# A change to a kernel

A Trainium2 kernel in raw Bass. Each change is traced through the code before it is run; then its result is given, and at the end why.

## The inputs

From the reference program:

~~~python
D_MODEL = 1024
BATCH = 1
SEQ = 512
DEPTH = 2
GRID_W = 64
CTX_LEN = 256
N_MIXERS = 2
N_LAYERS_A = (DEPTH + N_MIXERS - 1) // N_MIXERS
N_LAYERS_B = DEPTH // N_MIXERS
N_MOD = 6
NORM_EPS = 1e-6
CHUNK = 128
GMLP_WIDTH = 2 * D_MODEL
GMLP_GROUP_CH = 128
GMLP_GROUPS = GMLP_WIDTH // GMLP_GROUP_CH
LN_EPS = 1e-5
RWKV_HEAD = 64
RWKV_HEADS = D_MODEL // RWKV_HEAD
DECAY_LORA = 64
AAA_LORA = 64
GATE_LORA = 160
GN_EPS = 64e-5
N_DIR = 2
N_GROUPS = 4
EXPERTS_PER_GROUP = 8
N_EXPERTS = N_GROUPS * EXPERTS_PER_GROUP
EXPERT_HIDDEN = 512
TOP_K = 2
MOE_BLOCK = 128
HEAD_DIM = 64
BLOCK = 128
A_HEADS = 8
A_KV_HEADS = 2
A_WINDOW = 128
B_HEADS = 8
B_CONFIGS = ((128, 1), (512, 4), (2048, 16))
NUM_BUCKETS = 32
MAX_DISTANCE = 2048
C_HEADS = 16
C_Q_RANK = 256
C_KV_RANK = 128
C_NOPE = 64
C_ROPE = 32
C_V = 64
ROPE_THETA = 10000.0
EPS = 1e-6
A_WIDTH = A_HEADS * HEAD_DIM
A_KV_WIDTH = A_KV_HEADS * HEAD_DIM
B_WIDTH = B_HEADS * HEAD_DIM
AB_WIDTH = A_WIDTH + B_WIDTH
def setup_inputs(seed=0):
    out = dict(first_inputs(seed))
    for name, value in second_inputs(seed + 1).items():
        if name != "x":
            out[name + "_2"] = value
    return out
def setup_inputs(seed=0):
    import zlib
    import numpy as np
    out = dict(_drawn_inputs(seed))
    spreads = {}
    factors = {'ga_b_in': 4.689,
     'ga_ln_g': 3.171,
     'ga_ln_b': 8.0,
     'ga_b_out': 4.057,
     'rw_w1': 6.46,
     'rw_w2': 7.443,
     'rw_a1': 2.755,
     'rw_k_k': 2.849,
     'rw_ln_g': 2.81,
     'rw_ln_b': 8.0,
     'moe_b_grp': 4.407,
     'moe_b_exp': 7.235,
     'norm_w_2': 8.0,
     'ab_sinks_2': 8.0,
     'c_q_norm_2': 8.0,
     'c_kv_norm_2': 8.0,
     'final_norm_2': 2.817}
    for name, (base, spread) in spreads.items():
        noise = np.random.default_rng([zlib.crc32(name.encode()), seed]).standard_normal(out[name].shape)
        drawn = base * np.exp(spread * noise) if base else spread * noise
        out[name] = jnp.asarray(drawn.astype(out[name].dtype))
    for name, factor in factors.items():
        out[name] = (out[name] * factor).astype(out[name].dtype)
    return out
~~~

## The kernel

This version passes the check below. Parts that the changes do not touch are left out, as marked.

~~~python
from contextlib import ExitStack, contextmanager
import numpy as np
import concourse.bass as bass
from concourse import mybir
P = 128
F32 = mybir.dt.float32
I32 = mybir.dt.int32
U32 = mybir.dt.uint32
ALU = mybir.AluOpType
ACT = mybir.ActivationFunctionType
AX = mybir.AxisListType.X
D = 1024
KD = D // P
T = 512
TC = 256
NT = T // P
NTA = (T + TC) // P
TA = T + TC
# ... lines 19 to 24 left out
def signals(nc, names, soft=None):
    soft = soft or {}
    with ExitStack() as held:
        sems = [soft[n] if n in soft else held.enter_context(nc.semaphore(n)) for n in names.split()]
# ... lines 29 to 32 left out
            def _(sp):
                for s in hard:
                    sp.sem_clear(s)
            if len(hard) < len(sems):
                @block.gpsimd
                def _(pool):
                    pool.dma_reset()
                    for n in names.split():
                        if n in soft:
                            pool.sem_clear(soft[n])
# ... lines 43 to 53 left out
    return bass.AP(tensor=ap.tensor, offset=ap.offset + offset, ap=[[0, parts], [1, n]])
def side_by_side(parts):
    where, cols, at = {}, [], 0
# ... lines 57 to 63 left out
    return side_by_side({"ident": i == j, "before": i < j, "ones": np.ones((P, P)), "iota": np.tile(np.arange(32), (P, 1))})
def scan_constants():
    i, j = np.meshgrid(np.arange(P), np.arange(P), indexing="ij")
    at, to = np.meshgrid(np.arange(P) % CHUNK, np.arange(CHUNK), indexing="ij")
# ... lines 68 to 70 left out
        "scan_keep": np.tile((np.arange(TA) % CHUNK != 0), (P, 1)),
# ... lines 72 to 81 left out
CHUNK = 64
# ... lines 83 to 86 left out
SCAN_WHERE, SCAN_CONST = scan_constants()
# ... lines 88 to 90 left out
        sb = lambda name, shape, dt=F32: held.enter_context(nc.sbuf_tensor(name, shape, dt))
        self.x = sb("x_tokens", [P, NTA, D])
        self.const = sb("const_cols", [P, CONST.shape[1]])
        self.ps = held.enter_context(nc.psum_tensor("banks", [P, 8, HALF], F32))
# ... lines 95 to 98 left out
    def c(self, name, parts=P):
        at, n = WHERE[name]
        return self.const[0:parts, at:at + n]
# ... lines 102 to 106 left out
            def _(sp):
                sp.dma_start(core.x[:, 0:NT, :], ins["x"].rearrange("a (t p) d -> p (a t) d", p=P)).then_inc(loaded, 16)
                sp.dma_start(core.x[:, NT:NTA, :], ins["ctx"].rearrange("a (t p) d -> p (a t) d", p=P)).then_inc(loaded, 16)
                sp.dma_start(core.const[:, :], ins["const"]).then_inc(loaded, 16)
                sp.wait_ge(loaded, 48)
# ... lines 112 to 117 left out
        sb = lambda name, shape, dt=F32: held.enter_context(nc.sbuf_tensor(name, shape, dt))
# ... lines 119 to 124 left out
        c_in, silu_done, c_turned, c_ready, cleared, bias_in, w0, w1, w2, w_used, product, taken, chain_s, scaled, stored = sems
# ... lines 126 to 199 left out
def norm_turn(core, tiles, gains, shifts, eps, hT, keep=None, then_load=None):
# ... lines 201 to 208 left out
        sb = lambda name, shape, dt=F32: held.enter_context(nc.sbuf_tensor(f"{name}_{tag}", shape, dt))
        spread = sb("spread_rows", [P, len(srcs), D])
# ... lines 211 to 215 left out
        spread_in, squared, rooted, rstd_ready, scaled, h_ready, turned, moved_low, moved_high, kept0, kept1, chain_s, act_s = sems
# ... lines 217 to 219 left out
            def _(sp):
                for k, (ap, at) in enumerate(srcs):
                    sp.dma_start(spread[:, k, :], rows(ap, at, D)).then_inc(spread_in, 16)
                if then_load is not None:
                    sp.wait_ge(h_ready, n)
                    then_load(sp)
                if keep is not None:
                    sp.wait_ge(kept[0], 16 * ((n + 1) // 2))
                    sp.wait_ge(kept[1], 16 * (n // 2))
# ... lines 229 to 294 left out
def gmlp(core, hT):
# ... lines 296 to 302 left out
    with ExitStack() as held:
        sb = lambda name, shape, dt=F32: held.enter_context(nc.sbuf_tensor(name, shape, dt))
# ... lines 305 to 346 left out
            def _(pool):
                with nc.allow_non_contiguous_dma(reason="2048 bias values, one by one"):
                    pool.dma_start(b_u[:, :], ins["ga_b_in"][0, 0:W].rearrange("(k p) -> p k", p=P)).then_inc(cols_in, 16)
# ... lines 350 to 439 left out
        with nc.Block() as block:
# ... lines 441 to 453 left out
            def _(dve):
                chain = Chain(dve, chain_s)
# ... lines 456 to 495 left out
E = 32
# ... lines 497 to 501 left out
def moe(core, layer, nt):
# ... lines 503 to 505 left out
    with ExitStack() as held:
        sb = lambda name, shape, dt=F32: held.enter_context(nc.sbuf_tensor(f"{name}_{layer}", shape, dt))
# ... lines 508 to 514 left out
        index = sb("cell_index", [P, nb, 2], I32)
# ... lines 516 to 537 left out
        sb = lambda name, shape, dt=F32: held.enter_context(nc.sbuf_tensor(f"{name}_{layer}", shape, dt))
# ... lines 539 to 589 left out
            def _(act):
                act.wait_ge(shifted, 1)
                act.activation(grp[:, 3, :, :], grp[:, 0, :, :], ACT.Exp).then_inc(exp_done, 1)
                act.wait_ge(second, 1)
                act.activation(m[:, 7, :], m[:, 6, :], ACT.Exp).then_inc(exp2_done, 1)
# ... lines 595 to 661 left out
            def _(pool):
                pool.wait_ge(cells_set, 16)
                pool.wait_ge(entry_in, 16)
                pool.wait_ge(cells_ready, 1)
                for c in range(2):
                    for t in range(nt):
                        pool.indirect_dma_start(cells, bass.IndirectOffsetOnAxis(ap=cell[:, c, t:t + 1], axis=0),
                                                entry[:, c, t, :], None).then_inc(scattered, 16)
                pool.wait_ge(scattered, 16 * 2 * nt)
def experts(core, layer, nb, h_rows, y_rows, index, wg, wu, wd, gate_src, up_src, down_src, gate_in, up_in, down_in):
    nc = core.nc
    ps = core.ps
    X_LOW, X_HIGH, G, U, H, Y = 0, 1, 2, 3, 4, 5
    with ExitStack() as held:
        sb = lambda name, shape, dt=F32: held.enter_context(nc.sbuf_tensor(f"{name}_{layer}", shape, dt))
# ... lines 677 to 698 left out
            def _(sp):
                with sp.Fori(0, E // 2 - 1) as i:
                    for r in range(2):
                        sp.wait_ge(g_sum, 2 * i + (r + 1))
                        sp.dma_start(wg[:, r, :, :], gate_src[bass.ds(2 * i + (r + 2), 1)].rearrange("a p k f -> p (a k) f")).then_inc(gate_in[r], 16)
                        sp.wait_ge(u_sum, 2 * i + (r + 1))
                        sp.dma_start(wu[:, r, :, :], up_src[bass.ds(2 * i + (r + 2), 1)].rearrange("a p k f -> p (a k) f")).then_inc(up_in[r], 16)
                        sp.wait_ge(y_sum, 2 * i + (r + 1))
                        sp.dma_start(wd[:, r, :, :], down_src[bass.ds(2 * i + (r + 2), 1)].rearrange("a p k f -> p (a k) f")).then_inc(down_in[r], 16)
# ... lines 708 to 818 left out
    nc, ps = core.nc, core.ps
    with ExitStack() as held:
        sb = lambda name, shape, dt=F32: held.enter_context(nc.sbuf_tensor(f"{name}_b{layer}", shape, dt))
# ... lines 822 to 836 left out
                        def _(sp):
                            e = sp.value_load(beyond[0:1, bass.ds(b + 1, 1)], min_val=0, max_val=E - 1)
                            sp.dma_start(wg[:, 0, :, :], gate_src[bass.ds(e, 1)].rearrange("a p k f -> p (a k) f")).then_inc(w_in, 16)
                            sp.dma_start(wu[:, 0, :, :], up_src[bass.ds(e, 1)].rearrange("a p k f -> p (a k) f")).then_inc(w_in, 16)
                            sp.dma_start(wd[:, 0, :, :], down_src[bass.ds(e, 1)].rearrange("a p k f -> p (a k) f")).then_inc(w_in, 16)
                        @block.gpsimd
                        def _(pool):
                            pool.tensor_copy(lanes[:, :], index[:, bass.ds(b + E, 1), :].rearrange("p a c -> p (a c)")).then_inc(lanes_set, 1)
                            pool.wait_ge(lanes_set, 1)
                            pool.indirect_dma_start(xs[:, :], None, h_rows, bass.IndirectOffsetOnAxis(ap=lanes[:, 0:1].bitcast(U32), axis=0)).then_inc(x_in, 16)
                            pool.wait_ge(y_ready, 2)
                            pool.indirect_dma_start(y_rows, bass.IndirectOffsetOnAxis(ap=lanes[:, 1:2].bitcast(U32), axis=0), ys[:, :], None).then_inc(y_out, 16)
                            pool.wait_ge(y_out, 16)
# ... lines 850 to 871 left out
                        def _(act):
                            act.wait_ge(gu_sum, 1)
                            act.activation(sg[:, :], ps[:, 2, :], ACT.Silu).then_inc(silu_done, 1)
# ... lines 875 to 890 left out
        sb = lambda name, shape, dt=F32: held.enter_context(nc.sbuf_tensor(f"{name}_{layer}", shape, dt))
# ... lines 892 to 898 left out
            def _(sp):
                for st in range(2):
                    ap, at = mod_row(core, layer, st, 5)
                    sp.dma_start(gt[:, st, :], rows(ap, at, D)).then_inc(gate_rows_in, 16)
                for t in range(nt):
                    if t >= 2:
                        sp.wait_ge(y_added, t - 1)
                    sp.dma_start(y[:, t % 2, :, :], y_rows[0:2 * tl, :].rearrange("(c t p) d -> t p c d", c=2, p=P)[t]).then_inc(y_in[t % 2], 16)
# ... lines 907 to 917 left out
DIRS = 2
# ... lines 919 to 922 left out
CHUNKS = TA // CHUNK
LEVELS = 6
PARAMS = ("mu0", "mu1", "mu2", "mu3", "mu4", "mu5", "w0_0", "w0_1", "a0_0", "a0_1", "k_k", "k_a", "r_k", "one_less_k_a")
SQRT_E = float(np.exp(-0.5))
# ... lines 927 to 940 left out
def run(steps):
    for _ in steps:
        pass
def rwkv(core, layer):
    nc, ins = core.nc, core.ins
    with ExitStack() as held:
        sb = lambda name, shape, dt=F32: held.enter_context(nc.sbuf_tensor(name, shape, dt))
        dram = lambda name, shape: nc.dram_tensor(name, shape, F32, kind="Internal").ap()
        r_dram, k_dram = dram("r_channels", [KD, P, TA]), dram("k_channels", [KD, P, TA])
        v_dram, y_dram = dram("v_rows", [TA, D]), dram("y_rows_rwkv", [T, D])
        x_parked = dram("x_parked", [T, D])
        params = sb("channel_params", [P, len(PARAMS), KD])
# ... lines 953 to 963 left out
def projections(core, hT, params, tw, ta, tg, tg2, r_dram, k_dram, v_dram, x_parked):
    nc, ins = core.nc, core.ins
    ps = core.ps
    HT2 = TA // 2
    with ExitStack() as held:
        sb = lambda name, shape, dt=F32: held.enter_context(nc.sbuf_tensor(name, shape, dt))
# ... lines 970 to 977 left out
        params_in, small_in, w_in0, w_in1, xx_ready, mix_ready, lora_sum, lora_done, product, moved, st0, st1, st2, st3, chain_s, x_stored = s
# ... lines 979 to 984 left out
        with nc.Block() as block:
            @block.gpsimd
            def _(pool):
                with nc.allow_non_contiguous_dma(reason="vectors laid out by channel on partitions"):
                    col = lambda ap: ap.rearrange("a (k p) -> p a k", p=P)
# ... lines 990 to 1091 left out
def recurrence(core, params, tw, ta, bonus, r_dram, k_dram, v_dram, y_dram):
    nc, ins = core.nc, core.ins
    with ExitStack() as held:
        sb = lambda name, shape, dt=F32: held.enter_context(nc.sbuf_tensor(name, shape, dt))
        con = sb("scan_masks", [P, SCAN_CONST.shape[1]])
        sets = [{
            "AR": sb(f"a_and_r{q}", [P, DIRS, NTA, 2, P]),
            "B": sb(f"b_scaled{q}", [P, DIRS, TA]), "K": sb(f"k_scaled{q}", [P, DIRS, TA]),
            "V": sb(f"v_tokens_two_heads{q}", [P, NTA, P]),
            "E": sb(f"exp_whole{q}", [P, DIRS, CHUNKS]),
# ... lines 1102 to 1107 left out
        c_ = lambda name, n=1: con[:, SCAN_WHERE[name][0]:SCAN_WHERE[name][0] + n * SCAN_WHERE[name][1]]
# ... lines 1109 to 1111 left out
                def _(sp):
                    sp.dma_start(con[:, :], ins["scan_const"]).then_inc(const_in, 16)
                    sp.wait_ge(const_in, 16)
# ... lines 1115 to 1117 left out
        prepare = Prepare(core, held, c_, params, tw, ta, bonus, r_dram, k_dram, v_dram)
        def two_heads(c, q, nxt, prev):
            if nxt is not None:
                prepare.begin(nxt, sets[1 - q])
            scan = Scan(core, prev, outs[1 - q], state, y_tokens, y_dram) if prev is not None else None
            chunks(core, c_, {**sets[q], "kept": outs[q]}, scratch, scan, prepare if nxt is not None else None)
# ... lines 1124 to 1146 stand in the diff
        self.c, self.to = c, to
    def use(self, sems):
        self.s = dict(zip(self.SIGNALS.split(), sems))
    def alone(self):
        with signals(self.core.nc, self.SIGNALS) as sems:
            self.use(sems)
            with self.core.nc.Block() as block:
                @block.sync
                def _(sp):
                    self.load(sp)
                @block.tensor
                def _(pe):
                    run(self.on_tensor(pe))
                @block.scalar
                def _(act):
                    run(self.on_scalar(act))
# ... lines 1163 to 1174 stand in the diff
        s, ps, H2 = self.s, self.core.ps, TA // 2
        pe.wait_ge(s["lora_in"], 32)
        for n, (w, src) in enumerate(((self.w2, self.tw), (self.a2, self.ta))):
            for z in range(DIRS):
                part = slice(z * LORA, (z + 1) * LORA)
                if n or z:
                    pe.wait_ge(s["sig_done"], 2 * (2 * n + z))
                for half in range(2):
                    pe.matmul(ps[:, 2 + 4 * half, 0:H2], w[part, :], src[part, half * H2:(half + 1) * H2], start=True, stop=True).then_inc(s["lora_sum"], 1)
# ... lines 1184 to 1192 stand in the diff
            last = pe.matmul(ps[:, 7, 2 * t:2 * t + 2], self.kk2[:, t * P:(t + 1) * P], self.c_("head_pick"), start=True, stop=True)
        last.then_inc(s["bonus_sum"], 1)
# ... lines 1195 to 1201 stand in the diff
                    act.wait_ge(s["lora_sum"], 4 * n + 2 * z + half + 1)
# ... lines 1203 to 1306 stand in the diff
    ORDER = [CTX + LAT, CTX[::-1] + LAT[::-1]]
    NC = len(CTX)
    ROW = [slice(0, 64), slice(64, 128)]
    def __init__(self, core, c, b, S, y_tokens, y_dram):
        self.core, self.c, self.b, self.S, self.y_tokens, self.y_dram = core, c, b, S, y_tokens, y_dram
    def use(self, sems):
        self.s = dict(zip(self.SIGNALS.split(), sems))
    def alone(self):
        with signals(self.core.nc, self.SIGNALS) as sems:
# ... lines 1316 to 1318 left out
                def _(sp):
                    self.store(sp)
                @block.tensor
                def _(pe):
                    run(self.on_tensor(pe))
                @block.scalar
                def _(act):
                    self.on_scalar(act)
                @block.vector
                def _(dve):
                    run(self.on_vector(dve))
    def store(self, sp):
        sp.wait_ge(self.s["y_moved"], 1)
        sp.dma_start(self.y_dram.rearrange("(t p) d -> p t d", p=P)[:, :, bass.ds(self.c * P, P)], self.y_tokens[:, :, :]).then_inc(self.s["y_stored"], 16)
        sp.wait_ge(self.s["y_stored"], 16)
    def on_tensor(self, pe):
        s, ps, b, S, NC, row = self.s, self.core.ps, self.b, self.S, self.NC, self.ROW
        for j in range(CHUNKS):
            if j:
                pe.wait_ge(s["state"], DIRS * j)
# ... lines 1339 to 1346 left out
            if j >= NC:
                if j > NC:
                    pe.wait_ge(s["y_added"], DIRS * (j - NC))
# ... lines 1350 to 1360 left out
    def on_vector(self, dve):
        s, ps, b, S, NC = self.s, self.core.ps, self.b, self.S, self.NC
        dve.memset(S[:, :, :, :], 0.0).then_inc(s["state_set"], 1)
        for j in range(CHUNKS):
# ... lines 1365 to 1368 left out
                    dve.scalar_tensor_tensor(S[:, z, (j + 1) % 2, :], ps[:, 3, z * CHUNK:(z + 1) * CHUNK], b["E"][:, z, ch:ch + 1], b["G"][:, z, ch, :],
                                             ALU.mult, ALU.add).then_inc(s["state"], 1)
            if j >= NC:
                dve.wait_ge(s["read"], j - NC + 1)
                if j > NC:
                    dve.wait_ge(s["y_added"], DIRS * (j - NC))
# ... lines 1375 to 1379 left out
    def on_scalar(self, act):
        act.wait_ge(self.s["y_turned"], 1)
        act.activation(self.y_tokens[:, :, :].rearrange("p t c -> p (t c)"), self.core.ps[:, 3, :], ACT.Copy).then_inc(self.s["y_moved"], 1)
def chunk_scratch(sb):
    two = lambda name, shape: [sb(f"{name}{h}", shape) for h in range(2)]
    LR, MR = two("l_and_rb", [P, 4, 2, CHUNK]), two("m_and_rk", [P, 4, 2, CHUNK])
# ... lines 1386 to 1391 left out
def chunks(core, c_, b, scratch, scan, prepare):
    nc, ps = core.nc, core.ps
    PAIRS = [(4, 5), (0, 1), (2, 3)]
    out = b["kept"]
    with ExitStack() as held:
# ... lines 1397 to 1404 left out
        s = held.enter_context(signals(nc, "products by_dve by_act by_pool dve_chain pool_chain" + (" " + Scan.SIGNALS if scan else "")
                                       + (" " + Prepare.SIGNALS if prepare else "")))
        products, by_dve, by_act, by_pool, chain_s, pool_s = s[:6]
        rest = 6
        if scan:
            rest += len(Scan.SIGNALS.split())
            scan.use(s[6:rest])
# ... lines 1412 to 1417 stand in the diff
        by_dir = lambda ap: ap.rearrange("p (z t) c -> p z t c", z=DIRS)
        both = lambda name, n, w: c_(name, n).rearrange("p (z c) -> p z c", z=DIRS)[:, :, 0:w].unsqueeze(2).to_broadcast([P, DIRS, 2, w])
        fours = lambda ap, w=CHUNK: ap.rearrange("p (u c) -> p u c", c=w)
        with nc.Block() as block:
            @block.sync
            def _(sp):
                if prepare:
                    prepare.load(sp)
                if scan:
                    scan.store(sp)
            @block.tensor
            def _(pe):
                ahead = prepare.on_tensor(pe) if prepare else nothing
                behind = scan.on_tensor(pe) if scan else nothing
                for rnd, pair in enumerate(PAIRS):
# ... lines 1433 to 1436 left out
                    wait = lambda sem, order, name, back=0: pe.wait_ge(sem, order.of(name, rnd - back)) if rnd >= back else None
                    ar = 2 if lat else 1
# ... lines 1439 to 1470 left out
                    for n in lv:
# ... lines 1472 to 1482 left out
                        for h in range(2):
# ... lines 1484 to 1487 left out
                                        pe.matmul(ps[row[cc], 4 * h, u * CHUNK:(u + 1) * CHUNK], XX[h][row[cc], 1, u, :], Z[h][row[cc], u, :], start=True, stop=True)
                            for u in range(4):
                                for cc in range(2):
# ... lines 1491 to 1497 stand in the diff
                            next(ahead, None)
                    if rnd == 2 and prepare:
                        if scan:
                            pe.wait_ge(scan.s["y_added"], DIRS * 2 * NT)
# ... lines 1502 to 1508 stand in the diff
                    for h in range(2):
                        wait(by_dve, DVE, f"XX{LEVELS - 1}_{h}")
# ... lines 1511 to 1548 left out
                run(ahead)
                run(behind)
            @block.vector
            def _(dve):
                do = Chain(dve, chain_s)
# ... lines 1554 to 1559 stand in the diff
                    for h in range(2):
                        dve.wait_ge(products, PE.of("P1", rnd))
                        DVE.mark(dve.tensor_tensor(by_dir(LR[h][:, :, :, :].rearrange("p u a c -> p u (a c)")[:, :, 0:wide]),
                                                   by_dir(fours(ps[:, 4 * h, :], P)[:, :, 0:wide]), both("lt0", 4, wide), ALU.mult), by_dve, f"LR_{h}")
                    for h in range(2):
                        dve.wait_ge(products, PE.of("XA", rnd))
                        DVE.mark(dve.tensor_tensor(by_dir(XX[h][:, 0, :, :]), by_dir(fours(ps[:, 4 * h + 1, 0:4 * CHUNK])), both("x0", 2, CHUNK), ALU.mult),
                                 by_dve, f"XA_{h}")
                    for h in range(2):
                        dve.wait_ge(products, PE.of("P2", rnd))
                        DVE.mark(dve.tensor_tensor(by_dir(MR[h][:, :, :, :].rearrange("p u a c -> p u (a c)")[:, :, 0:wide]),
                                                   by_dir(fours(ps[:, 4 * h + 2, :], P)[:, :, 0:wide]), both("lt0", 4, wide), ALU.mult), by_dve, f"MR_{h}")
                    for n in lv:
                        for h in range(2):
                            dve.wait_ge(products, PE.of(f"XX{n}_{h}", rnd))
# ... lines 1575 to 1584 stand in the diff
                            for z in range(DIRS):
                                at = out["Q"][:, z, pair[0] * P:(pair[1] + 1) * P].rearrange("p (t a c) -> p t a c", a=2, c=CHUNK)[:, :, cc, :]
                                dve.tensor_tensor(at, fours(ps[:, 4 * cc, 2 * z * CHUNK:(2 * z + 2) * CHUNK]),
                                                  b["AR"][:, z, pair[0]:pair[1] + 1, 1, inner[cc]], ALU.add)
                        at = slice(2 * pair[0] + cc, 2 * pair[1] + cc + 1, 2)
# ... lines 1590 to 1593 left out
                    dve.wait_ge(products, PE.of("F", rnd))
# ... lines 1595 to 1603 left out
            def _(act):
                copy = lambda dst, src: act.activation(dst, src, ACT.Copy)
                ahead = prepare.on_scalar(act) if prepare else nothing
                for rnd, pair in enumerate(PAIRS):
                    need = lambda name: act.wait_ge(products, PE.of(name, rnd))
# ... lines 1609 to 1616 left out
                        ACTS.mark(copy(AM[h][:, :, 1, :], fours(ps[:, 4 * h + 2, 0:4 * CHUNK])), by_act, f"MV_{h}")
                    for n in lv:
# ... lines 1619 to 1632 stand in the diff
                    need("YC")
                    if pair[0] < NT:
                        for cc in range(2):
                            at = out["Y"][:, pair[0] * P:(pair[1] + 1) * P].rearrange("p (t a c) -> p t a c", a=2, c=CHUNK)[:, :, cc, :]
                            last = copy(at, fours(ps[:, 4 * cc + 1, 0:2 * CHUNK]))
                        ACTS.mark(last, by_act, "YC")
# ... lines 1639 to 1650 stand in the diff
                    for h in range(2):
                        L = by_dir(LR[h][:, :, 0, :])
                        pool.wait_ge(by_dve, DVE.of(f"LR_{h}", rnd))
                        POOL.mark(pool.tensor_tensor(by_dir(LQ[h][:, 1, :, :]), L, quarters(1), ALU.mult), by_pool, f"LQ1_{h}")
                        do(pool.tensor_tensor(by_dir(XX[h][:, 1, :, :]), L, quarters(0), ALU.mult))
                        pool.wait_ge(by_dve, DVE.of(f"XA_{h}", rnd))
                        xx = XX[h][:, :, :, :].rearrange("p a u c -> p (a u) c")
                        POOL.mark(pool.tensor_tensor(xx, xx, ident, ALU.add), by_pool, f"XX0_{h}")
                    for n in lv[1:]:
                        for h in range(2):
# ... lines 1661 to 1666 stand in the diff
    with ExitStack() as held:
        sb = lambda name, shape, dt=F32: held.enter_context(nc.sbuf_tensor(name, shape, dt))
# ... lines 1669 to 1671 left out
        spread = sb("head_gain_bias", [P, 3, D])
# ... lines 1673 to 1681 left out
        with nc.Block() as block:
            @block.sync
            def _(sp):
                for n, (ap, at) in enumerate(((ins["rw_ln_g"], 0), (ins["rw_ln_b"], 0), mod_row(core, layer, 0, 2))):
                    sp.dma_start(spread[:, n, :], rows(ap, at, D)).then_inc(small_in, 16)
# ... lines 1687 to 1778 left out
A_HEADS, B_HEADS, C_HEADS = 8, 8, 16
# ... lines 1780 to 1804 left out
def norm_in_place(core, gain, dst=None):
# ... lines 1806 to 1808 left out
        sb = lambda name, shape, dt=F32: held.enter_context(nc.sbuf_tensor(f"{name}_{tag}", shape, dt))
# ... lines 1810 to 1816 left out
            def _(sp):
                sp.dma_start(g[:, :], rows(*gain, D)).then_inc(gain_in, 16)
                if dst is not None:
                    for t in range(NT):
                        sp.wait_ge(x_ready, t + 1)
                        sp.dma_start(dst[t * P:(t + 1) * P, :], core.x[:, t, :]).then_inc(stored, 16)
                    sp.wait_ge(stored, 16 * NT)
            @block.scalar
            def _(act):
                do = Chain(act, act_s)
                for t in range(NT):
                    do(act.activation(junk[:, :], core.x[:, t, :], ACT.Square, accum_out=ss[:, t:t + 1]))
                act.sem_inc(squared, 1)
                act.wait_ge(rooted, 1)
                act.activation(ss[:, :], ss[:, :], ACT.Sqrt).then_inc(root_ready, 1)
# ... lines 1832 to 1842 left out
def attention(core, tag, units, w, w_out, w_in):
    nc, ps = core.nc, core.ps
    n = len(units)
    with ExitStack() as held:
        sb = lambda name, shape, dt=F32: held.enter_context(nc.sbuf_tensor(f"{name}_{tag}", shape, dt))
# ... lines 1848 to 1854 left out
        with nc.Block() as block:
            @block.sync
            def _(sp):
                sp.dma_start(w[:, :, :], w_out.rearrange("(k p) n -> p k n", p=P)).then_inc(w_in, 16)
# ... lines 1859 to 1884 left out
            def _(dve):
                do = Chain(dve, chain_s)
                for i in range(n + 4):
                    if i < n:
                        _, _, bias, scale, _, sink, _ = units[i]
# ... lines 1890 to 1925 left out
    nc, ps = core.nc, core.ps
    with ExitStack() as held:
        sb = lambda name, shape, dt=F32: held.enter_context(nc.sbuf_tensor(f"{name}_{tag}", shape, dt))
# ... lines 1929 to 1956 left out
            def _(act):
                for t in range(NT):
                    if t >= 2:
                        act.wait_ge(out_sum, 2 * (t - 1))
                    act.wait_ge(turned, 2 * t + 2)
                    act.activation(oT[:, t % 2, 4:8, :].rearrange("p k c -> p (k c)"), ps[:, 1, :], ACT.Copy).then_inc(high, 1)
# ... lines 1963 to 1983 left out
def window_layer(core):
    nc, ins, ps = core.nc, core.ins, core.ps
    with ExitStack() as held:
        sb = lambda name, shape, dt=F32: held.enter_context(nc.sbuf_tensor(name, shape, dt))
# ... lines 1988 to 1991 left out
        bias = sb("bias_tables", [P, 2, A_HEADS, T])
# ... lines 1993 to 2015 left out
    nc, ins, ps = core.nc, core.ins, core.ps
    with ExitStack() as held:
        sb = lambda name, shape, dt=F32: held.enter_context(nc.sbuf_tensor(name, shape, dt))
# ... lines 2019 to 2056 left out
            def _(sp):
                for n, parts in enumerate(LOADS):
                    if n >= RING:
                        sp.wait_ge(product, last_of(n - RING))
                    for c0, cols, at in parts:
                        sp.dma_start(ring[:, n % RING, :, at:at + cols], w[:, :, c0:c0 + cols]).then_inc(w_in[n % RING], 16)
# ... lines 2063 to 2097 left out
            def _(act):
                for i, (n, kind, at, cols, dst) in enumerate(SUMS):
                    act.wait_ge(product, i + 1)
                    src = ps[:, i % BANKS, :] if kind == "ch" else ps[:, i % BANKS, 0:cols]
                    act.activation(dst, src, ACT.Silu if n >= 5 else ACT.Copy).then_inc(moved, 1)
            @block.vector
            def _(dve):
                for j in range(4):
                    n = SPAN // 2
                    dve.wait_ge(e_sum, j + 1)
                    dve.tensor_copy(by_dist[:, j // 2, (j % 2) * n:(j % 2 + 1) * n], ps[0:A_HEADS, 6 + j % 2, 0:n]).then_inc(e_moved, 1)
                for g in range(TABLES):
                    dve.wait_ge(table_sum, g + 1)
                    dve.tensor_copy(bias[:, g // A_HEADS, g % A_HEADS, :], ps[:, 6 + g % 2, :]).then_inc(table_ready, 1)
def latent_layer(core):
    nc, ins, ps = core.nc, core.ins, core.ps
    with ExitStack() as held:
        sb = lambda name, shape, dt=F32: held.enter_context(nc.sbuf_tensor(name, shape, dt))
# ... lines 2116 to 2132 left out
def latent_inputs(core, hT, qT, kT, v, z, con):
    nc, ins, ps = core.nc, core.ins, core.ps
    HF = ROPE // 2
    with ExitStack() as held:
        sb = lambda name, shape, dt=F32: held.enter_context(nc.sbuf_tensor(name, shape, dt))
# ... lines 2138 to 2158 left out
        with nc.Block() as block:
            @block.gpsimd
            def _(pool):
                with nc.allow_non_contiguous_dma(reason="512 positions, by token on partitions"):
                    pool.dma_start(pos_i[:, :], ins["positions_2"].rearrange("a (t p) -> p (a t)", p=P)).then_inc(pos_in, 16)
# ... lines 2164 to 2261 left out
            def _(dve):
# ... lines 2263 to 2298 left out
                tmp = turns[:, :, 0, :]
# ... lines 2300 to 2336 left out
        core = Core(nc, held, ins)
# ... lines 2338 to 2363 left out
    for layer, tiles in ((0, NTA), (1, NT)):
# ... lines 2365 to 2373 left out
~~~

## The check

Each version is built for the chip and then run in the instruction-level simulator with its race detector on. The run must end, and the outputs must be finite and agree with the reference within bounds. A version can fail by a data race, a semaphore race, a deadlock, NaN or inf, wrong values, a read of memory that it has not written, or a refusal by the build. The simulator fills memory that was never written with NaN and refuses most reads of bytes that still belong to an earlier tile. The race detector takes semaphore waits and drains, with what follows from them, as order. Queue order serves between TensorE's matmuls and transposes, except in the row-tile case below; on another engine it does not order a compute instruction's write after an earlier compute instruction's read, whatever the distance. It also counts as data races, when nothing orders them, two engines on one PSUM bank and 32-partition quadrant, reads included; two matmuls from different row tiles of one tiling mode into one bank and quadrant; and two Pool instructions in which different Q7 cores both read or both write the same 16 partitions, the cores being counted from each operand's start partition. A wait on an engine's compute instruction covers its earlier compute instructions. Most reads of SBUF or PSUM bytes last written under another tensor's name are refused, padding included.

## Change 1, to the kernel above

~~~diff
--- before.py
+++ after.py
@@ -1124,23 +1124,24 @@
         prepare.begin(0, sets[0])
         prepare.alone()
         two_heads(0, 0, 1, None)
-        with nc.Fori(0, KD // 2 - 1) as i:
-            two_heads(i * 2 + 1, 1, i * 2 + 2, i * 2)
-            two_heads(i * 2 + 2, 0, i * 2 + 3, i * 2 + 1)
-        two_heads(KD - 1, 1, None, KD - 2)
+        for c in range(1, KD):
+            two_heads(c, c % 2, c + 1 if c + 1 < KD else None, c - 1)
         Scan(core, KD - 1, outs[1], state, y_tokens, y_dram).alone()
 class Prepare:
-    SIGNALS = "rk_in lora_in v_in lora_sum sig_done kk_ready norm_sum norm_sq norm_root chain cum_ready exps_done exps_used prod_ready bonus_sum"
+    SIGNALS = ("k_in r_in lora_in v_in cols_ready lora_sum sig_done kk_ready norm_sum norm_root norm_inv norm_wide norm_back kk_unit cum_ready before_ready "
+               "exps_done mod_ready k_changed kk_a ar_ready kms_ready prod_ready bonus_sum chain pool_chain_p act_chain_p")
     def __init__(self, core, held, c_, params, tw, ta, bonus, r_dram, k_dram, v_dram):
         self.core, self.c_, self.params, self.tw, self.ta, self.bonus = core, c_, params, tw, ta, bonus
         self.r_dram, self.k_dram, self.v_dram = r_dram, k_dram, v_dram
         sb = lambda name, shape: held.enter_context(core.nc.sbuf_tensor(name, shape, F32))
         scratch = core.x[:, :, :].rearrange("p t d -> p (t d)")
-        self.r, self.k, self.kk, self.kk2, self.km, self.kms, self.tmp, self.before = \
+        self.r, self.k, self.kk, self.kk2, self.km0, self.km1, self.mod0, self.mod1 = \
             (scratch[:, n * TA:(n + 1) * TA] for n in range(8))
-        self.cum, self.e_neg = sb("log_decay_sum", [P, TA]), sb("exp_minus_cum", [P, TA])
+        self.cum, self.e_neg = sb("decay_sum", [P, DIRS, TA]), sb("exp_minus_cum", [P, DIRS, TA])
         self.lg, self.a = sb("log_decay", [P, DIRS, TA]), sb("a_gate", [P, DIRS, TA])
-        self.tot = sb("log_decay_whole", [P, CHUNKS])
+        self.tot = sb("decay_whole", [P, DIRS, CHUNKS])
+        self.norm = sb("kk_norm", [P, NTA, 2])
+        self.tiny = sb("kk_tiny", [P, 1])
         self.w2, self.a2 = sb("lora_w2", [P, P]), sb("lora_a2", [P, P])
         self.pc = sb("params_here", [P, len(PARAMS)])
     def begin(self, c, to):
@@ -1163,12 +1164,15 @@
                 @block.vector
                 def _(dve):
                     run(self.on_vector(dve))
+                @block.gpsimd
+                def _(pool):
+                    run(self.on_pool(pool))
     def load(self, sp):
         s, ins, c = self.s, self.core.ins, self.c
-        sp.dma_start(self.r, self.r_dram[bass.ds(c, 1)].rearrange("a p t -> p (a t)")).then_inc(s["rk_in"], 16)
-        sp.dma_start(self.k, self.k_dram[bass.ds(c, 1)].rearrange("a p t -> p (a t)")).then_inc(s["rk_in"], 16)
+        sp.dma_start(self.k, self.k_dram[bass.ds(c, 1)].rearrange("a p t -> p (a t)")).then_inc(s["k_in"], 16)
         sp.dma_start(self.w2[:, :], ins["rw_w2"][0].rearrange("z r d -> (z r) d")[:, bass.ds(c * P, P)]).then_inc(s["lora_in"], 16)
         sp.dma_start(self.a2[:, :], ins["rw_a2"][0].rearrange("z r d -> (z r) d")[:, bass.ds(c * P, P)]).then_inc(s["lora_in"], 16)
+        sp.dma_start(self.r, self.r_dram[bass.ds(c, 1)].rearrange("a p t -> p (a t)")).then_inc(s["r_in"], 16)
         sp.dma_start(self.to["V"][:, :, :], self.v_dram.rearrange("(t p) d -> p t d", p=P)[:, :, bass.ds(c * P, P)]).then_inc(s["v_in"], 16)
         sp.wait_ge(s["v_in"], 16)
     def on_tensor(self, pe):
@@ -1184,9 +1188,14 @@
                 yield
         pe.wait_ge(s["kk_ready"], 1)
         pe.wait_ge(s["sig_done"], 8)
-        for half in range(2):
-            last = pe.matmul(ps[:, 2 + 4 * half, 0:H2], self.c_("head_ones"), self.kk2[:, half * H2:(half + 1) * H2], start=True, stop=True)
+        for t in range(NTA):
+            last = pe.matmul(ps[:, 2, 2 * t:2 * t + 2], self.kk2[:, t * P:(t + 1) * P], self.c_("head_pick"), start=True, stop=True)
         last.then_inc(s["norm_sum"], 1)
+        yield
+        pe.wait_ge(s["norm_wide"], 1)
+        for t in range(NTA):
+            last = pe.transpose(ps[:, 2 + 4 * (t // 3), (t % 3) * P:(t % 3 + 1) * P], self.kk2[:, t * P:(t + 1) * P], self.core.c("ident"))
+        last.then_inc(s["norm_back"], 1)
         yield
         pe.wait_ge(s["prod_ready"], 1)
         for t in range(NT):
@@ -1195,7 +1204,12 @@
         yield
     def on_scalar(self, act):
         s, ps, H2, pc = self.s, self.core.ps, TA // 2, self.pc
-        act.wait_ge(s["cum_ready"], 1)
+        col = lambda name: pc[:, PARAMS.index(name):PARAMS.index(name) + 1]
+        act.wait_ge(s["cols_ready"], 1)
+        act.wait_ge(s["k_in"], 16)
+        act.activation(self.kk, self.k, ACT.Copy, scale=col("k_k"))
+        act.activation(self.kk2, self.k, ACT.Square, scale=col("k_k")).then_inc(s["kk_ready"], 1)
+        yield
         for n, (dst, at) in enumerate(((self.lg, 6), (self.a, 8))):
             for z in range(DIRS):
                 for half in range(2):
@@ -1203,104 +1217,112 @@
                     act.activation(dst[:, z, half * H2:(half + 1) * H2], ps[:, 2 + 4 * half, 0:H2], ACT.Sigmoid,
                                    bias=pc[:, at + z:at + z + 1]).then_inc(s["sig_done"], 1)
                 yield
-        act.wait_ge(s["norm_sq"], 1)
-        act.activation(self.tmp, self.tmp, ACT.Sqrt).then_inc(s["norm_root"], 1)
+        act.wait_ge(s["norm_sum"], 1)
+        act.activation(self.norm[:, :, :].rearrange("p t h -> p (t h)"), ps[:, 2, 0:2 * NTA], ACT.Sqrt, bias=self.tiny[:, :]).then_inc(s["norm_root"], 1)
+        act.wait_ge(s["sig_done"], 8)
+        act.activation(self.mod0, self.a[:, 0, :], ACT.Identity, scale=col("k_a"), bias=col("one_less_k_a")).then_inc(s["mod_ready"], 1)
+        yield
+        act.wait_ge(s["norm_inv"], 1)
+        act.activation(self.kk2.rearrange("p (t h c) -> p t h c", t=NTA, h=2), self.norm[:, :, :].unsqueeze(3).to_broadcast([P, NTA, 2, 64]),
+                       ACT.Copy).then_inc(s["norm_wide"], 1)
+        yield
+        act.activation(self.mod1, self.a[:, 1, :], ACT.Identity, scale=col("k_a"), bias=col("one_less_k_a")).then_inc(s["mod_ready"], 1)
         yield
         for z in range(DIRS):
-            act.wait_ge(s["cum_ready"], z + 2)
-            if z:
-                act.wait_ge(s["exps_used"], 1)
-            act.activation(self.e_neg[:, :], self.cum[:, :], ACT.Exp, scale=-1.0).then_inc(s["exps_done"], 1)
+            cum, before = self.cum[:, z, :], self.lg[:, z, :]
+            act.wait_ge(s["cum_ready"], z + 1)
+            act.activation(self.e_neg[:, z, :], cum, ACT.Exp, scale=SQRT_E).then_inc(s["exps_done"], 1)
             yield
-            act.activation(self.before, self.before, ACT.Exp).then_inc(s["exps_done"], 1)
+            act.wait_ge(s["before_ready"], z + 1)
+            act.activation(before, before, ACT.Exp, scale=-SQRT_E).then_inc(s["exps_done"], 1)
             yield
-            act.activation(self.to["E"][:, z, :], self.tot[:, :], ACT.Exp)
+            act.activation(self.to["E"][:, z, :], self.tot[:, z, :], ACT.Exp, scale=-SQRT_E)
             act.wait_ge(s["exps_done"], 3 * z + 1)
-            act.activation(self.cum[:, :], self.cum[:, :], ACT.Exp).then_inc(s["exps_done"], 1)
+            act.activation(cum, cum, ACT.Exp, scale=-SQRT_E).then_inc(s["exps_done"], 1)
             yield
     def on_vector(self, dve):
         s, ps, H2, b, pc = self.s, self.core.ps, TA // 2, self.to, self.pc
-        r, k, kk, kk2, km, kms, tmp, before = self.r, self.k, self.kk, self.kk2, self.km, self.kms, self.tmp, self.before
-        cum, tot, lg, a = self.cum[:, :], self.tot[:, :], self.lg, self.a
+        r, kk, kk2, km = self.r, self.kk, self.kk2, [self.km0, self.km1]
         by_chunk = lambda ap: ap.rearrange("p (c t) -> p c t", t=CHUNK)
         spread = lambda ap: ap.unsqueeze(2).to_broadcast([P, CHUNKS, CHUNK])
         tiles = lambda ap: ap.rearrange("p (t c) -> p t c", c=P)
         col = lambda name: pc[:, PARAMS.index(name):PARAMS.index(name) + 1]
         do = Chain(dve, s["chain"])
-        def sums(z):
-            L = lg[:, z, :]
+        dve.memset(self.tiny[:, :], 1e-12)
+        do(dve.tensor_copy(pc[:, :], self.params[:, :, bass.ds(self.c, 1)].rearrange("p n a -> p (n a)")))
+        dve.sem_inc(s["cols_ready"], 1)
+        yield
+        for z in range(DIRS):
             dve.wait_ge(s["sig_done"], 2 * z + 2)
-            do(dve.tensor_scalar(L, L, -SQRT_E, None, ALU.mult))
+            do(dve.tensor_tensor_scan(self.cum[:, z, :], self.c_("scan_keep"), self.lg[:, z, :], 0.0, ALU.mult, ALU.add))
+            do(dve.tensor_copy(self.tot[:, z, :], by_chunk(self.cum[:, z, :])[:, :, CHUNK - 1]))
+            if z == 0:
+                dve.sem_inc(s["cum_ready"], 1)
             yield
-            do(dve.tensor_tensor_scan(cum, self.c_("scan_keep"), L, 0.0, ALU.mult, ALU.add))
-            yield
-            do(dve.tensor_copy(tot, by_chunk(cum)[:, :, CHUNK - 1]))
-            if z:
-                do(dve.tensor_tensor(cum, L, cum, ALU.subtract))
-                yield
-                do(dve.tensor_tensor(by_chunk(cum), by_chunk(cum), spread(tot), ALU.add))
-                yield
-            do(dve.tensor_tensor(before, cum, L, ALU.subtract))
-            dve.sem_inc(s["cum_ready"], 1)
-            yield
-        def changed_k(z):
-            dve.wait_ge(s["sig_done"], 4 + 2 * z + 2)
-            do(dve.tensor_scalar(tmp, a[:, z, :], col("k_a"), col("one_less_k_a"), ALU.mult, ALU.add))
-            yield
-            do(dve.tensor_tensor(km, k, tmp, ALU.mult))
-            yield
-            if z == 0:
-                do(dve.tensor_copy(kms, km))
-            else:
-                do(dve.tensor_tensor(kms, kms, km, ALU.add))
-            yield
-        def scaled(z):
-            do(dve.tensor_tensor(tmp, kk, a[:, z, :], ALU.mult))
-            yield
-            ar = b["AR"][:, z, :, :, :]
-            dve.wait_ge(s["exps_done"], 3 * z + 1)
-            do(dve.tensor_tensor(b["B"][:, z, :], tmp, self.e_neg[:, :], ALU.mult))
-            yield
-            do(dve.tensor_tensor(b["K"][:, z, :], km, self.e_neg[:, :], ALU.mult))
-            yield
-            dve.wait_ge(s["exps_done"], 3 * z + 2)
-            do(dve.scalar_tensor_tensor(ar[:, :, 0, :], tiles(kk), -1.0, tiles(before), ALU.mult, ALU.mult))
-            yield
-            dve.wait_ge(s["exps_done"], 3 * z + 3)
-            do(dve.tensor_tensor(ar[:, :, 1, :], tiles(r), tiles(cum), ALU.mult))
-            dve.sem_inc(s["exps_used"], 1)
-            yield
-        do(dve.tensor_copy(pc[:, :], self.params[:, :, bass.ds(self.c, 1)].rearrange("p n a -> p (n a)")))
+        cum = self.cum[:, 1, :]
+        do(dve.tensor_tensor(cum, self.lg[:, 1, :], cum, ALU.subtract))
+        yield
+        do(dve.tensor_tensor(by_chunk(cum), by_chunk(cum), spread(self.tot[:, 1, :]), ALU.add))
         dve.sem_inc(s["cum_ready"], 1)
-        dve.wait_ge(s["rk_in"], 32)
-        do(dve.tensor_scalar(kk, k, col("k_k"), None, ALU.mult))
-        yield
-        do(dve.tensor_tensor(kk2, kk, kk, ALU.mult))
-        dve.sem_inc(s["kk_ready"], 1)
-        yield
-        yield from sums(0)
-        yield from changed_k(0)
-        dve.wait_ge(s["norm_sum"], 1)
-        for half in range(2):
-            last = dve.tensor_scalar(tmp[:, half * H2:(half + 1) * H2], ps[:, 2 + 4 * half, 0:H2], 1e-12, None, ALU.add)
-        do(last)
-        dve.sem_inc(s["norm_sq"], 1)
         yield
         dve.wait_ge(s["norm_root"], 1)
-        do(dve.reciprocal(tmp, tmp))
+        dve.reciprocal(self.norm[:, :, :], self.norm[:, :, :]).then_inc(s["norm_inv"], 1)
         yield
-        do(dve.tensor_tensor(kk, kk, tmp, ALU.mult))
+        dve.wait_ge(s["norm_back"], 1)
+        for half in range(2):
+            at = slice(half * H2, (half + 1) * H2)
+            last = dve.tensor_tensor(kk[:, at], ps[:, 2 + 4 * half, 0:H2], kk[:, at], ALU.mult)
+        do(last)
+        dve.sem_inc(s["kk_unit"], 1)
         yield
-        yield from scaled(0)
-        yield from sums(1)
-        yield from changed_k(1)
-        yield from scaled(1)
-        do(dve.scalar_tensor_tensor(kk2, kms, col("r_k"), r, ALU.mult, ALU.mult))
-        dve.sem_inc(s["prod_ready"], 1)
+        for z in range(DIRS):
+            dve.wait_ge(s["exps_done"], 3 * z + 1)
+            dve.wait_ge(s["k_changed"], z + 1)
+            dve.tensor_tensor(b["K"][:, z, :], km[z], self.e_neg[:, z, :], ALU.mult)
+            yield
+            def minus_kk():
+                dve.wait_ge(s["exps_done"], 3 * z + 2)
+                dve.scalar_tensor_tensor(b["AR"][:, z, :, 0, :], tiles(kk), -1.0, tiles(self.lg[:, z, :]), ALU.mult, ALU.mult)
+            if z == 0:
+                minus_kk()
+                yield
+            dve.wait_ge(s["kk_a"], z + 1)
+            dve.tensor_tensor(b["B"][:, z, :], self.a[:, z, :], self.e_neg[:, z, :], ALU.mult)
+            yield
+            if z == 1:
+                minus_kk()
+                yield
+        dve.wait_ge(s["r_in"], 16)
+        dve.wait_ge(s["kms_ready"], 1)
+        dve.scalar_tensor_tensor(kk2, self.mod0, col("r_k"), r, ALU.mult, ALU.mult).then_inc(s["prod_ready"], 1)
         yield
         dve.wait_ge(s["bonus_sum"], 1)
         do(dve.tensor_copy(self.bonus[:, :, bass.ds(self.c * 2, 2)], ps[:, 7, 0:2 * NT].rearrange("p (t h) -> p t h", h=2)))
         yield
+    def on_pool(self, pool):
+        s, b = self.s, self.to
+        km, mod = [self.km0, self.km1], [self.mod0, self.mod1]
+        tiles = lambda ap: ap.rearrange("p (t c) -> p t c", c=P)
+        for z in range(DIRS):
+            pool.wait_ge(s["cum_ready"], z + 1)
+            pool.tensor_tensor(self.lg[:, z, :], self.cum[:, z, :], self.lg[:, z, :], ALU.subtract).then_inc(s["before_ready"], 1)
+            yield
+        for z in range(DIRS):
+            pool.wait_ge(s["mod_ready"], z + 1)
+            pool.tensor_tensor(km[z], self.k, mod[z], ALU.mult).then_inc(s["k_changed"], 1)
+            yield
+        pool.wait_ge(s["k_changed"], 2)
+        pool.tensor_tensor(self.mod0, self.km0, self.km1, ALU.add).then_inc(s["kms_ready"], 1)
+        yield
+        pool.wait_ge(s["kk_unit"], 1)
+        for z in range(DIRS):
+            pool.tensor_tensor(self.a[:, z, :], self.kk, self.a[:, z, :], ALU.mult).then_inc(s["kk_a"], 1)
+            yield
+        pool.wait_ge(s["r_in"], 16)
+        for z in range(DIRS):
+            pool.wait_ge(s["exps_done"], 3 * z + 3)
+            pool.tensor_tensor(b["AR"][:, z, :, 1, :], tiles(self.r), tiles(self.cum[:, z, :]), ALU.mult).then_inc(s["ar_ready"], 1)
+            yield
 class Scan:
     SIGNALS = "state_set stepped state read y_added y_turned y_moved y_stored"
     CTX, LAT = list(range(2 * NT, 2 * NTA)), list(range(2 * NT))
@@ -1412,6 +1434,7 @@
         if prepare:
             prepare.use(s[rest:])
         nothing = iter(())
+        IDLE = [(0, 1), (0, 2), (1, 1)]
         units = [(z, ti) for z in range(DIRS) for ti in range(2)]
         row = inner = [slice(0, 64), slice(64, 128)]
         quads = [(h, cc) for h in range(2) for cc in range(2)]
@@ -1491,7 +1514,7 @@
                                     last = pe.matmul(ps[row[cc], 4 * h, (4 + u) * CHUNK:(5 + u) * CHUNK], Z[h][row[cc], u, :], XX[h][row[cc], 1, u, :], start=True, stop=True)
                             PE.mark(last, products, f"XX{n}_{h}")
                         next(behind, None)
-                        if rnd == 0:
+                        if rnd == 0 or (rnd == 1 and n == 1):
                             if n == 1 and prepare:
                                 wait(by_act, ACTS, "MV_0")
                                 wait(by_act, ACTS, "MV_1")
@@ -1502,7 +1525,9 @@
                         next(ahead)
                     wait(by_act, ACTS, "MV_0")
                     if rnd == 0 and prepare:
-                        pe.wait_ge(prepare.s["norm_sq"], 1)
+                        pe.wait_ge(prepare.s["norm_root"], 1)
+                    if rnd == 1 and prepare:
+                        pe.wait_ge(prepare.s["kk_unit"], 1)
                     for u, (z, ti) in enumerate(units):
                         last = pe.transpose(ps[:, 2, u * P:(u + 1) * P], b["K"][:, z, tok(ti)], core.c("ident"))
                     PE.mark(last, products, "TK")
@@ -1554,6 +1579,7 @@
                 ahead = prepare.on_vector(dve) if prepare else nothing
                 behind = scan.on_vector(dve) if scan else nothing
                 dve.tensor_copy(out["E"][:, :, :], b["E"][:, :, :])
+                next(ahead, None)
                 for rnd, pair in enumerate(PAIRS):
                     lat = pair[0] < NT
                     wide = 2 * CHUNK if lat else CHUNK
@@ -1575,10 +1601,9 @@
                             at = slice(0 if n < LEVELS - 1 else 4 * CHUNK, 8 * CHUNK)
                             x = XX[h][:, :, :, :].rearrange("p a u c -> p (a u c)")[:, at]
                             DVE.mark(dve.tensor_tensor(x, ps[:, 4 * h, at], x, ALU.add), by_dve, f"XX{n}_{h}")
-                            if h == 0 and n < LEVELS - 1:
-                                next(ahead, None)
                         next(behind, None)
-                        next(ahead, None)
+                        if (rnd, n) not in IDLE:
+                            next(ahead, None)
                     dve.wait_ge(products, PE.of("G", rnd))
                     for cc in range(2):
                         if lat:
@@ -1619,14 +1644,14 @@
                         for h in range(2):
                             need(f"Z{n}_{h}")
                             ACTS.mark(copy(Z[h][:, :, :].rearrange("p u c -> p (u c)"), ps[:, 4 * h + 1, 0:4 * CHUNK]), by_act, f"Z{n}_{h}")
-                        if (rnd == 0 and n <= 4) or (rnd == 2 and n <= 3):
+                        if rnd < 2 or n <= 2:
                             next(ahead, None)
                     if rnd == 2 and scan:
                         scan.on_scalar(act)
+                    if rnd == 0:
+                        next(ahead, None)
                     need("TK")
                     ACTS.mark(copy(Kk[:, :, :].rearrange("p u c -> p (u c)"), ps[:, 2, :]), by_act, "TK")
-                    if rnd == 0:
-                        next(ahead, None)
                     for h in range(2):
                         need(f"WU_{h}")
                         ACTS.mark(copy(WU[:, :, :, h, :], ps[:, 4 * h + 1, :].rearrange("p (u a c) -> p u a c", u=4, a=2)), by_act, f"WU_{h}")
@@ -1639,12 +1664,12 @@
                     else:
                         ACTS.skip(act, by_act, "YC")
                     if rnd == 0:
-                        for _ in range(3):
-                            next(ahead, None)
+                        next(ahead, None)
                 run(ahead)
             @block.gpsimd
             def _(pool):
                 do = Chain(pool, pool_s)
+                ahead = prepare.on_pool(pool) if prepare else nothing
                 quarters = lambda n: c_(f"q1_{n}", 2).rearrange("p (z c) -> p z c", z=DIRS).unsqueeze(2).to_broadcast([P, DIRS, 2, CHUNK])
                 ident = c_("ident64").unsqueeze(1).to_broadcast([P, 8, CHUNK])
                 for rnd, pair in enumerate(PAIRS):
@@ -1661,6 +1686,13 @@
                             if n > 2:
                                 pool.wait_ge(products, PE.of(f"Z{n - 2}_{h}", rnd))
                             POOL.mark(pool.tensor_tensor(by_dir(LQ[h][:, n % 2, :, :]), by_dir(LR[h][:, :, 0, :]), quarters(n), ALU.mult), by_pool, f"LQ{n}_{h}")
+                        if rnd:
+                            next(ahead, None)
+                    if rnd < 2:
+                        next(ahead, None)
+                    if rnd == 0:
+                        next(ahead, None)
+                run(ahead)
 def rwkv_out(core, layer, tg, tg2, bonus, v_dram, y_dram, x_parked):
     nc, ins, ps = core.nc, core.ins, core.ps
     HEADS = 2 * KD
~~~

### Trace

1. The diff in order:
 - `recurrence`: `nc.Fori` becomes a Python loop over c = 1..7.
 - `SIGNALS`: `rk_in` splits into `k_in` and `r_in`; about a dozen names are new.
 - Buffers: `cum`, `e_neg` and `tot` gain a DIRS axis; `norm` and `tiny` are new; scratch slots become `km0 km1 mod0 mod1`.
 - `alone`: a Pool stream.
 - `load`: k first, r later.
 - `on_tensor`: norm sums by `head_pick` into bank 2, then transposes into banks 2 and 6.
 - `on_scalar`: kk, kk2, root, mods, widening and exponentials.
 - `on_vector`: rewritten. `on_pool`: new.
 - `chunks`: a table `IDLE` and new places for `next(ahead)` on PE, DVE, ACT and Pool.

2. Unrolling. c = 1 gives (1, 1, 2, 0), c = 2 gives (2, 0, 3, 1), c = 7 gives (7, 1, None, 6). These equal the old calls. Scratch is 8 × 768 = 6144 floats, which is NTA × D = 6 × 1024, so it fits. `cum` and `e_neg` together add 6 KiB a partition; the full total cannot be formed from the printed lines.

3. Are `tiny` and `pc` written before ACT reads them? The `tiny` memset precedes `do(dve.tensor_copy(pc...))`, then `cols_ready` is raised, and ACT starts with `act.wait_ge(s["cols_ready"], 1)`. The old code raised a signal after `do` in the same form. Both bytes are ordered.

4. Norm arithmetic. `kk2[:, t*P:(t+1)*P]` against `head_pick` gives tokens × 2 at columns 2t..2t+1 of bank 2. Each matmul has start=True on disjoint columns and none accumulates. ACT takes the root with bias 1e-12, DVE inverts it, and ACT widens it into `kk2` as (t h c). The transposes put tile t at bank 2 + 4*(t//3), column (t%3)*128, three tiles a bank, so `ps[:, 2 + 4*half, 0:384]` matches. ACT overwrites `kk2` only after `norm_inv`, which follows `norm_sum`.

5. Decay. `lg` now keeps the plain sigmoid, and `scale=SQRT_E` or `-SQRT_E` restores both signs. For z = 1, cum = lg − scan + tot, as before. Does Pool overwrite `lg` too early? It waits `cum_ready` z+1, raised after the scan and, for z = 1, after the subtract. ACT overwrites `cum` after `before_ready` z+1, so Pool's read is over. Closed.

6. Other hand-offs. Pool writes `a` after its own waits on `mod_ready` 1 and 2, so ACT's reads are done. `mod0` becomes the sum after `k_changed` 2. DVE's `B` waits `kk_a`, and its product waits `r_in` and `kms_ready`. DVE writes `kk2` after `norm_back`. No unordered pair turns up here.

7. PSUM in the pipeline. In round 0, PE takes the four lora steps at n = 1..4 and the norm at n = 5, with `norm_root` awaited before TK. In round 1 at n = 1 it waits MV_0 and MV_1, then transposes, and `kk_unit` is awaited before TK. Banks 2 and 6 are released by those waits.

8. ACT has 14 steps: kk, four sigmoids, root, widen, mod1, six exponentials. Its slots are 5 + 1 + 1 in round 0, 5 in round 1 and n = 1, 2 in round 2, which is 14. Pool has 9 steps: 2 in round 0, 5 in round 1, 2 at n = 2, 3 of round 2. Both counts fit.

9. DVE has 15 steps: 1 columns, 2–3 scans, 4–5 cum, 6 reciprocal, 7 kk, 8–13 scaling, 14 `prod_ready`, 15 `dve.wait_ge(s["bonus_sum"], 1)`. The printed slots are 1 before the rounds, n = 3, 4, 5 in round 0, and n = 2..5 in round 1. That is 8 before round 2, plus any in the unprinted tails after G and F. What do those tails hold? Call their count over rounds 0 and 1 H.

10. The passing version bounds H. The old generator had 31 steps: kk 2, sums(0) 3, changed_k 3, norm 3, scaled 5, sums(1) 5, changed_k 3, scaled 5, product as 30th, bonus as 31st. Its printed slots are 9 a round (4 at h == 0, 5 at the end of n). In round 2, PE's `next(ahead)` after the n loop waits `prod_ready` before TK, and DVE next waits G, which PE issues later. So step 30 had to run by n = 5 of round 2: 27 + H ≥ 30, and H is at least 3. The old bonus step also could not come before XX4 was written, so H is small. Two calls a round, H = 4, puts step 31 exactly on the last slot.

11. The new order also asks for at least two tail calls in round 0. ACT's seventh slot, after YC of round 0, waits `norm_inv`, which is DVE step 6, and round 0's printed slots reach only step 4. Two a round satisfies that.

12. Round 2 with H = 4: 12 steps are done on entry. n = 1 takes step 13 (`exps_done` 5, ACT at n = 1), n = 2 takes step 14 and raises `prod_ready`, and n = 3 takes step 15, which waits `bonus_sum`. `IDLE = [(0, 1), (0, 2), (1, 1)]` holds no slot of round 2.

13. Who raises `bonus_sum`? PE's step, and PE calls it only in `if rnd == 2 and prepare:` after the whole n loop; `rnd == 0 or (rnd == 1 and n == 1)` gives no earlier slot. To leave the loop PE must run n = 5 on the XX that DVE writes at n = 4. DVE stands at n = 3, so XX4 is never written. PE waits for DVE and DVE for PE. With H = 3 the wait would fall at n = 4, after XX4 is marked, and PE could get through, provided `y_added` is already complete.

14. Forecast: memory ordering and arithmetic hold on the printed lines. The fault to expect is the early bonus wait on DVE in round 2, met in the first `two_heads(0, 0, 1, None)`, on every schedule if the unprinted tails give two calls a round. Their exact number stays unseen, which leaves some room for a pass.

Verdict before the run: it deadlocks (chance of passing: 36 in 100).

### Result

The version deadlocked.

~~~text
DeadlockException: Deadlock detected!
simulate(): machine quiescent with 13 timeline(s) still parked — deadlock:
  Core 0: DVE waits for PE, PE waits for DVE.
  The program has branches, so an instruction said to be still to come may never run.
  Core 0: DVE is stuck at I-6514 (TensorCopy, kernel.py:1300): bonus_sum (Sem178) is 0 and must be >= 1. PE I-6238 (Matmult, kernel.py:1202) would add 1, but comes 37 instructions after I-6197, where PE is stuck.
  Core 0: PE is stuck at I-6197 (EventSemaphore, just before kernel.py:1503): by_dve (Sem128) is 48 and must be >= 49. DVE I-6517 (TensorTensor, kernel.py:1603) would add 1
~~~

## Trying a fix

Step 13 found this. DVE is parked at `bonus_sum` 0 of 1, and PE at `by_dve` 48 of 49, 37 instructions before the raise. A repair must postpone DVE's bonus step past XX5; idling slots (2, 3) and (2, 4) restores its former place.

~~~diff
--- before.py
+++ after.py
@@ -1435,5 +1435,5 @@
             prepare.use(s[rest:])
         nothing = iter(())
-        IDLE = [(0, 1), (0, 2), (1, 1)]
+        IDLE = [(0, 1), (0, 2), (1, 1), (2, 3), (2, 4)]
         units = [(z, ti) for z in range(DIRS) for ti in range(2)]
         row = inner = [slice(0, 64), slice(64, 128)]
~~~

`prod_ready` still rises at n = 2 of round 2, and the bonus wait moves to the end of n = 5, after both XX5 marks and DVE's `next(behind, None)`. PE can then leave its loop and raise `bonus_sum`. The place matches the passing version if the unprinted tails make four calls over two rounds, so `y_added` should be met too. The remaining risk is a hidden race or wrong values in the later calls, which have a scan. Chance of passing: 82 in 100.

The patched version passed the check.

The pass confirms that DVE's later bonus step ends the cycle; no chip ran it. "must postpone DVE's bonus step past XX5" is too strong: PE leaves its loop on XX4, so one idle slot might do, provided `y_added` is complete, and this was not tried. "its former place" rested on the unprinted tails. The patch cures the order without a new wait. The bonus copy moves two levels later; the rest of the change stays.

## Why change 1 failed

An engine that parks holds back everything queued behind it, so a wait interleaved into its loop must not precede work that the producer needs first. DVE needs `bonus_sum`, raised only behind PE's n loop, and that loop needs XX4. The old generator's 31 steps had kept the wait behind XX4.

A chip would hang too (not run): the Trainium skill's page on hangs lists an unsatisfiable set of semaphore waits as a cause.

The trace in hindsight. The forecast was right. Steps 9, 12 and 13 decided it: 15 DVE steps, 8 printed slots before round 2, and a bonus wait whose only producer sits after PE's n loop. The recounts of 15, 31, 14 and 9 steps hold.

Steps 9, 10 and 12 rested on the unprinted tails, with H = 4 a guess. The runs settle it. PE is stuck inside its loop, so the bonus call comes no later than n = 3. The patched version idles only slots from n = 3 on and passes, so the call comes no earlier: 12 calls precede round 2, and H is 4. Step 11's "asks for at least two tail calls" holds on the printed lines: ACT waits for `norm_inv` before round 1, and PE waits for ACT's `MV_0` there at n = 1, so DVE cannot reach slot (1, 2) first. Step 13's case of H = 3 falls away. The trace named no second fault.

To carry over. When a generator interleaved into an engine's loop gains or loses steps or slots, count which slot each waiting step lands on, and check that the producer's engine can reach the increment without work queued behind that wait.
